# A change to a kernel

A Trainium2 kernel in Tile. Each change is traced through the code before it is run; then its result is given, and at the end why.

## The inputs

From the reference program:

~~~python
D_MODEL = 1024
BATCH = 1
SEQ = 256
DEPTH = 2
D_MIX = D_MODEL
EPS = 1e-6
D_A = D_MIX // 2
HD_A = 64
H_A = D_A // HD_A
DILATED_CFGS = ((128, 1), (512, 4), (2048, 16))
Q_BLOCK = 128
NUM_BUCKETS = 32
REL_MAX_DIST = 1024
D_B = D_MIX // 4
HD_B = 64
H_B = D_B // HD_B
MLSTM_CHUNK = 64
D_C = D_MIX - D_A - D_B
HD_C = 64
H_C = D_C // HD_C
GDN_CHUNK = 64
CONV_W = 5
_SIZES = (D_A, D_A, D_A, D_A,
          D_B, D_B, D_B, 4 * H_B, D_B, D_B,
          3 * D_C, 4 * H_C, D_C)
N_IN = sum(_SIZES)
kernel_name = 'hybrid_dilated_mlstm_gdn_encoder'
_drawn_inputs = setup_inputs
def setup_inputs(seed: int = 0) -> dict:
    key = jax.random.key(seed)
    ks = jax.random.split(key, 14)
    nrm = jax.random.normal
    x = nrm(ks[0], (BATCH, SEQ, D_MODEL), jnp.float32)
    norm_w = 1.0 + 0.02 * nrm(ks[1], (DEPTH, D_MODEL), jnp.float32)
    w_in = nrm(ks[2], (DEPTH, D_MODEL, N_IN), jnp.float32) * D_MODEL ** -0.5
    w_out = nrm(ks[3], (DEPTH, D_MIX, D_MODEL), jnp.float32) * D_MIX ** -0.5
    qk_norm_w = 1.0 + 0.02 * nrm(ks[4], (DEPTH, 2, HD_A), jnp.float32)
    rel_bias = 0.1 * nrm(ks[5], (NUM_BUCKETS, H_A), jnp.float32)
    mlstm_i_bias = 0.1 * nrm(ks[6], (DEPTH, 2, H_B), jnp.float32)
    mlstm_f_bias = 3.0 + 3.0 * jax.random.uniform(ks[7], (DEPTH, 2, H_B), jnp.float32)
    mlstm_norm_w = 1.0 + 0.02 * nrm(ks[8], (DEPTH, HD_B), jnp.float32)
    gdn_conv_w = nrm(ks[9], (DEPTH, CONV_W, 3 * D_C), jnp.float32) * CONV_W ** -0.5
    gdn_a_log = jnp.log(jax.random.uniform(ks[10], (DEPTH, 2, H_C), jnp.float32, 1.0, 16.0))
    dt = jnp.exp(jax.random.uniform(ks[11], (DEPTH, 2, H_C), jnp.float32, np.log(1e-3), np.log(1e-1)))
    gdn_dt_bias = dt + jnp.log(-jnp.expm1(-dt))
    gdn_norm_w = 1.0 + 0.02 * nrm(ks[12], (DEPTH, HD_C), jnp.float32)
    return {'x': x, 'norm_w': norm_w, 'w_in': w_in, 'w_out': w_out, 'qk_norm_w': qk_norm_w,
            'rel_bias': rel_bias, 'mlstm_i_bias': mlstm_i_bias, 'mlstm_f_bias': mlstm_f_bias,
            'mlstm_norm_w': mlstm_norm_w, 'gdn_conv_w': gdn_conv_w, 'gdn_a_log': gdn_a_log,
            'gdn_dt_bias': gdn_dt_bias, 'gdn_norm_w': gdn_norm_w}
def setup_inputs(seed=0):
    import zlib
    import numpy as np
    out = dict(_drawn_inputs(seed))
    spreads = {}
    factors = {'qk_norm_w': 8.0,
     'rel_bias': 6.601,
     'mlstm_i_bias': 8.0,
     'mlstm_norm_w': 6.281,
     'gdn_norm_w': 7.025}
    for name, (base, spread) in spreads.items():
        noise = np.random.default_rng([zlib.crc32(name.encode()), seed]).standard_normal(out[name].shape)
        drawn = base * np.exp(spread * noise) if base else spread * noise
        out[name] = __import__('jax').numpy.asarray(drawn.astype(out[name].dtype))
    for name, factor in factors.items():
        out[name] = (out[name] * factor).astype(out[name].dtype)
    return out
~~~

## The kernel

This version passes the check below.

~~~python
import numpy as np
from contextlib import ExitStack
import concourse.bass as bass
import concourse.tile as tile
from concourse import mybir
from concourse._compat import with_exitstack
F32 = mybir.dt.float32
F32R = mybir.dt.float32r
AF = mybir.ActivationFunctionType
OP = mybir.AluOpType
AX = mybir.AxisListType
DEPTH, S, DM, NCHUNK = 2, 256, 1024, 21
EPS = 1e-6
NEG = -3.0e38
SILU, SIGM, LNEXP = 0, 1, 2
CHUNK_COLS = [3344, 3600, 3856, 1536, 1792, 2832, 3088, 4128,
              2048, 2304, 2560, 0, 256, 512, 768, 1024, 1280]
C_QKV, A_Z, B_O, B_Z, C_Z, B_Q, B_K, B_V, A_Q, A_K, A_V, W_OUT = 0, 3, 5, 6, 7, 8, 9, 10, 11, 13, 15, 17
@with_exitstack
def hybrid_encoder(ctx: ExitStack, tc: tile.TileContext, I, out, dbg=None):
    nc = tc.nc
    V, A, G, T = nc.vector, nc.scalar, nc.gpsimd, nc.tensor
    pool = lambda name, bufs=1, **kw: ctx.enter_context(tc.tile_pool(name=name, bufs=bufs, **kw))
    cp = pool("consts")
    wp = pool("weights", 3)
    sb = pool("work")
    dp = pool("scratch", 1, space=bass.MemoryType.DRAM)
    pj = pool("proj", 2, space=bass.MemoryType.PSUM)
    pm = pool("mix", 4, space=bass.MemoryType.PSUM)
    pc = pool("chain", 2, space=bass.MemoryType.PSUM)
    def proj_ps(name):
        return pj.tile([128, 512], F32, tag="pj", name=name)
    def mix_ps(name):
        return pm.tile([128, 512], F32, tag="mx", name=name)
    def chain_ps(name):
        return pc.tile([128, 512], F32, tag="cx", name=name)
    phases = []
    SETS = ("silu_and_others", "sigmoid_and_others", "natural_log_exp_and_others")
    def act(phase, out, in_, func, **kw):
        if not phases or phases[-1][0] != phase:
            phases.append((phase, [A.preload_act_table_set(SETS[phase])]))
            phases.append((phase, []))
        ins = A.activation(out, in_, func, **kw)
        phases[-1][1].append(ins)
        return ins
    def const(name, shape):
        t = cp.tile(shape, F32, name=name)
        nc.sync.dma_start(t, I[name])
        return t
    xT = sb.tile([128, 8, S], F32, name="xT")
    nc.sync.dma_start(xT, I["xT"])
    nw = const("nw", [128, DEPTH, 8])
    cw = const("cw", [128, DEPTH, 6, 5])
    gcol = const("gcol", [128, DEPTH, 2])
    gsel = const("gsel", [128, 3])
    qkw = const("qkw", [128, DEPTH, 2])
    ident = const("ident", [128, 128])
    hnw = const("hnw", [128, DEPTH, 2, 64])
    indc = const("indc", [128, 4, 8])
    inda = const("inda", [128, 8, 16])
    bcc = cp.tile([8, 4, 128], F32R, name="bcc_r")
    bca = cp.tile([16, 8, 128], F32R, name="bca_r")
    for name, t in (("bcc", bcc), ("bca", bca)):
        raw = wp.tile(list(t.shape), F32, tag="wr", name=name)
        nc.sync.dma_start(raw, I[name])
        G.tensor_copy(t, raw)
    ones = cp.tile([128, 128], F32, name="ones")
    V.memset(ones, 1.0)
    eps = cp.tile([128, 1], F32, name="eps")
    V.memset(eps, EPS)
    zeros = cp.tile([128, S], F32, name="zeros")
    G.memset(zeros, 0.0)
    wq = cp.tile([128, DEPTH], F32, name="wq")
    V.tensor_tensor(wq, qkw[:, :, 0], qkw[:, :, 1], op=OP.mult)
    Tt = cp.tile([128, 2, 8, 64], F32, name="Tt")
    G.memset(Tt, 0.0)
    vb = cp.tile([128, 2, 4, 65], F32, name="vb")
    G.memset(vb[:, :, :, 64:65], 1.0)
    def split_chunk(src, name, n):
        raw = wp.tile([128, 4, n], F32, tag="wr", name=f"wr{name}")
        nc.sync.dma_start(raw, src)
        lo = wp.tile([128, 4, n], F32R, tag="wl", name=f"wl{name}")
        hi = wp.tile([128, 4, n], F32R, tag="wh", name=f"wh{name}")
        A.activation(hi, raw, AF.Copy)
        V.tensor_tensor(lo, raw, hi.bitcast(F32), op=OP.subtract)
        return hi, lo
    def project(src, name, n, out, nm, by_token, xh, xl, halves=(0, 1)):
        for i, q in enumerate(halves):
            hi, lo = split_chunk(src[:, 4 * q:4 * q + 4], f"{name}_{q}", n)
            for m in range(nm):
                ps = out[:, 256 * m:256 * m + 256]
                s = slice(128 * m, 128 * m + 128)
                for k in range(4):
                    f, e = i + m + k == 0, i == 1 and m == nm - 1 and k == 3
                    x0, x1 = xh(4 * q + k), xl(4 * q + k)
                    if by_token:
                        ops = ((x0[:, s], hi[:, k]), (x1[:, s], hi[:, k]), (x0[:, s], lo[:, k]))
                    else:
                        ops = ((hi[:, k, s], x0), (hi[:, k, s], x1), (lo[:, k, s], x0))
                    for j, (a, b) in enumerate(ops):
                        T.matmul(ps, a, b, start=f and j == 0, stop=e and j == 2, skip_group_check=True)
    def newton(r, v, tmp):
        V.tensor_tensor(tmp, r, r, op=OP.mult)
        V.scalar_tensor_tensor(tmp, tmp, -0.5, v, op0=OP.mult, op1=OP.mult)
        V.scalar_tensor_tensor(r, tmp, 1.5, r, op0=OP.add, op1=OP.mult)
    def rsqrt(r, v, tmp):
        act(LNEXP, r, v, AF.Ln)
        act(LNEXP, r, r, AF.Exp, scale=-0.5)
        newton(r, v, tmp)
    def dump(name, ap):
        if dbg and name in dbg:
            nc.sync.dma_start(dbg[name], ap)
    xh = sb.tile([128, 8, S], F32R, name="xh")
    xl = sb.tile([128, 8, S], F32R, name="xl")
    yh2 = sb.tile([128, 4, S], F32R, name="yh2")
    yl2 = sb.tile([128, 4, S], F32R, name="yl2")
    td = dp.tile([8, 128, 384], F32, name="td")
    lnm = sb.tile([128, 384], F32, tag="E", bufs=2, name="lnm")
    nc.sync.dma_start(lnm, I["lnm"])
    for h in range(8):
        t = sb.tile([128, 384], F32, tag="T", bufs=3, name=f"T{h}")
        nc.sync.dma_start(t, I["relT"][:, h])
        G.tensor_tensor(t, t, lnm, op=OP.add)
        nc.sync.dma_start(td[h], t)
    st = {}
    def x_split(l, kt):
        if kt == 0:
            st["ssq"] = mix_ps(f"ssq{l}")
        sq = sb.tile([128, S], F32, tag="sq", bufs=2, name=f"xsq{l}_{kt}")
        A.activation(xh[:, kt], xT[:, kt], AF.Copy, scale=nw[:, l, kt:kt + 1])
        V.scalar_tensor_tensor(xl[:, kt], xT[:, kt], nw[:, l, kt:kt + 1], xh[:, kt].bitcast(F32),
                               op0=OP.mult, op1=OP.subtract)
        A.activation(sq, xT[:, kt], AF.Square)
        T.matmul(st["ssq"][:, :S], ones, sq, start=kt == 0, stop=kt == 7)
    for kt in range(8):
        x_split(0, kt)
    for l in range(DEPTH):
        v = sb.tile([128, S], F32, tag="ra", name=f"v{l}")
        tmp = sb.tile([128, S], F32, tag="rd", name=f"tmp{l}")
        rb = sb.tile([128, S], F32, name=f"rb", tag="rb")
        V.tensor_scalar(v, st["ssq"][:, :S], 1.0 / DM, EPS, op0=OP.mult, op1=OP.add)
        rsqrt(rb, v, tmp)
        rc_ps = mix_ps(f"rc{l}")
        for t in range(2):
            T.matmul(rc_ps[:, t:t + 1], rb[0:1, 128 * t:128 * t + 128], ones[0:1, 0:1], start=True, stop=True)
        rc = sb.tile([128, 2], F32, tag="rc", name=f"rcs{l}")
        V.tensor_copy(rc, rc_ps[:, 0:2])
        dump(f"rb{l}", rb)
        def proj(c, fin, by_token):
            ps = proj_ps(f"p{l}_{c}")
            project(I["W"][l, c], f"{l}_{c}", 256, ps, 2, by_token, lambda k: xh[:, k], lambda k: xl[:, k])
            for m in range(2):
                fin(m, ps[:, 256 * m:256 * m + 256])
        projT = lambda c, fin: proj(c, fin, False)
        projM = lambda c, fin: proj(c, fin, True)
        cv = sb.tile([128, 6, S], F32, tag="cv", name=f"cv{l}")
        cin = sb.tile([128, 6, S + 4], F32, tag="x6", name=f"cin{l}")
        G.memset(cin[:, :, 0:2], 0.0)
        G.memset(cin[:, :, S + 2:S + 4], 0.0)
        for c in range(3):
            def fin(m, ps, c=c):
                m += 2 * c
                V.tensor_tensor(cin[:, m, 2:S + 2], ps, rb, op=OP.mult)
                V.tensor_scalar(cv[:, m], cin[:, m, 0:S], cw[:, l, m, 0:1], None, op0=OP.mult)
                for j in range(1, 5):
                    V.scalar_tensor_tensor(cv[:, m], cin[:, m, j:j + S], cw[:, l, m, j:j + 1], cv[:, m],
                                           op0=OP.mult, op1=OP.add)
            projT(C_QKV + c, fin)
            act(SILU, cv[:, 2 * c:2 * c + 2], cv[:, 2 * c:2 * c + 2], AF.Silu)
        ps = proj_ps(f"pG{l}")[:, :S]
        project(I["WG"][l], f"g{l}", 128, ps, 1, False, lambda k: xh[:, k], lambda k: xl[:, k])
        gy = sb.tile([128, S], F32, tag="rg", name=f"gy{l}")
        V.tensor_tensor(gy, ps, rb, op=OP.mult)
        za = sb.tile([128, 4, S], F32, tag="za", name=f"za{l}")
        for c in range(2):
            def fin(m, ps, c=c):
                m += 2 * c
                V.tensor_tensor(za[:, m], ps, rb, op=OP.mult)
            projT(A_Z + c, fin)
            act(SILU, za[:, 2 * c:2 * c + 2], za[:, 2 * c:2 * c + 2], AF.Silu)
        zbc = sb.tile([128, 2, 2, 256], F32, tag="zbc", name=f"zbc{l}")
        for j, c in ((0, B_Z), (1, C_Z)):
            def fin(t, ps, j=j):
                act(SILU, zbc[:, j, t], ps, AF.Silu, scale=rc[:, t:t + 1])
                z4 = zbc[:, j, t].rearrange("p (h d) -> p h d", d=64)
                G.tensor_tensor(z4, z4, hnw[:, l, j][:, None, :].to_broadcast([128, 4, 64]), op=OP.mult)
            projM(c, fin)
        so = sb.tile([128, 2, 256], F32, tag="so", name=f"so{l}")
        def fin(t, ps):
            act(SIGM, so[:, t], ps, AF.Sigmoid, scale=rc[:, t:t + 1])
        projM(B_O, fin)
        dump(f"cv{l}", cv)
        dump(f"za{l}", za)
        ec = sb.tile([128, 1], F32, tag="ec", name=f"ec{l}")
        sp = sb.tile([128, S], F32, tag="rs", name=f"sp{l}")
        V.tensor_scalar(gy, gy, gcol[:, l, 0:1], gsel[:, 0:1], op0=OP.add, op1=OP.mult)
        act(LNEXP, sp, gy, AF.Abs)
        act(LNEXP, sp, sp, AF.Exp, scale=-1.0)
        act(LNEXP, sp, sp, AF.Ln, bias=1.0)
        act(LNEXP, ec, gcol[:, l, 1:2], AF.Exp)
        V.scalar_tensor_tensor(sp, gy, 0.0, sp, op0=OP.max, op1=OP.add)
        lg = sb.tile([64, S], F32, tag="ra", name=f"lg{l}")
        cum = sb.tile([64, S], F32, tag="cum", name=f"cum{l}")
        dd = sb.tile([64, S], F32, tag="rd", name=f"dd{l}")
        mm = sb.tile([64, S], F32, tag="mm", name=f"mm{l}")
        rt = sb.tile([128, S], F32, tag="rt", name=f"rt{l}")
        V.tensor_scalar(lg, sp[0:64], ec[0:64], -1.0, op0=OP.mult, op1=OP.mult)
        V.tensor_scalar(gy[64:128], gy[64:128], gsel[64:128, 1:2], None, op0=OP.mult)
        V.scalar_tensor_tensor(dd, sp[64:128], gsel[64:128, 2:3], gy[64:128], op0=OP.mult, op1=OP.add)
        def scan(o, i, op):
            V.tensor_tensor_scan(o[0:32], zeros[0:32], i[0:32], 0.0, OP.add, op)
            V.tensor_tensor_scan(o[32:64, ::-1], zeros[32:64], i[32:64, ::-1], 0.0, OP.add, op)
        scan(cum, lg, OP.add)
        V.tensor_tensor(rt[0:64], dd, cum, op=OP.subtract)
        scan(mm, rt, OP.max)
        V.tensor_tensor(rt[64:128], mm, cum, op=OP.add)
        rows = dp.tile([16, 2, 128], F32, tag="rows", name=f"rows{l}")
        bcg = sb.tile([128, 8, S], F32, tag="u8a", name=f"bcg{l}")
        bcm = sb.tile([128, 8, S], F32, tag="u8b", name=f"bcm{l}")
        for d in range(2):
            for t in range(2):
                ts = slice(128 * t, 128 * t + 128)
                nc.sync.dma_start(rows[8 + 4 * d:12 + 4 * d, 1 - t], cum[32 * d + 4:32 * d + 8, ts])
        nc.sync.dma_start(bcg, rows[8:16].rearrange("r a b -> (r a b)").partition_broadcast(128))
        for d in range(2):
            for t in range(2):
                ts = slice(128 * t, 128 * t + 128)
                nc.sync.dma_start(rows[4 * d:4 * d + 4, 1 - t], mm[32 * d:32 * d + 4, ts])
        nc.sync.dma_start(bcm, rows[0:8].rearrange("r a b -> (r a b)").partition_broadcast(128))
        ps = chain_ps(f"rt{l}")
        for t in range(2):
            T.transpose(ps[:, 128 * t:128 * t + 128], rt[:, 128 * t:128 * t + 128], ident)
        col = sb.tile([128, 2, 128], F32, tag="col", name=f"col{l}")
        V.tensor_copy(col, ps[:, 0:256].rearrange("p (t c) -> p t c", t=2))
        dump(f"rt{l}", rt)
        ss = chain_ps(f"ssc{l}")[0:8, :S]
        for c in range(2):
            sq = sb.tile([128, 2, S], F32, tag="sq2", bufs=2, name=f"csq{l}_{c}")
            act(LNEXP, sq, cv[:, 2 * c:2 * c + 2], AF.Square)
            for m in range(2):
                T.matmul(ss, indc[:, 2 * c + m], sq[:, m], start=c + m == 0, stop=c + m == 2)
        def rows_split(n, r):
            h = sb.tile([16, S], F32R, tag="rowh", name=f"rh{n}{l}")
            w = sb.tile([16, S], F32R, tag="rowl", name=f"rl{n}{l}")
            k = r.shape[0]
            V.tensor_copy(h[:k], r)
            V.tensor_tensor(w[:k], r, h[:k].bitcast(F32), op=OP.subtract)
            return h[:k], w[:k]
        v8 = sb.tile([16, S], F32, tag="ra", name=f"vc{l}")
        r8 = sb.tile([16, S], F32, tag="rg", name=f"rcc{l}")
        t8 = sb.tile([16, S], F32, tag="rd", name=f"tc{l}")
        V.tensor_scalar(v8[:8], ss, EPS, None, op0=OP.add)
        rsqrt(r8[:8], v8[:8], t8[:8])
        rh, rl = rows_split("c", r8[:8])
        for m in range(4):
            ps = chain_ps(f"bcc{l}_{m}")[:, :S]
            T.matmul(ps, bcc[:, m], rh, start=True, stop=False)
            T.matmul(ps, bcc[:, m], rl, start=False, stop=True)
            V.tensor_tensor(cv[:, m], cv[:, m], ps, op=OP.mult)
        ps = chain_ps(f"vT{l}")
        for t in range(2):
            for m in range(2):
                T.transpose(ps[:, 256 * t + 128 * m:256 * t + 128 * m + 128],
                            cv[:, 4 + m, 128 * t:128 * t + 128], ident)
        vv = sb.tile([128, 2, 256], F32, tag="vv", name=f"vv{l}")
        V.tensor_copy(vv[0:64], ps[0:64].rearrange("p (t c) -> p t c", t=2))
        A.activation(vv[64:128, 0], ps[64:128, 256:512], AF.Copy)
        A.activation(vv[64:128, 1], ps[64:128, 0:256], AF.Copy)
        def decay(d, h, r, cidx, sub):
            e = sb.tile([128, 384], F32, tag="E", bufs=2, name=f"E{l}_{d}{h}{sub}")
            ops = (OP.subtract, OP.max) if sub else (OP.add, OP.min)
            b = (bcm if sub else bcg)[:, r]
            for o, i, t in (((0, 256), (0, 256), 0), ((256, 384), (0, 128), 1)) if d == 0 else \
                    (((0, 128), (128, 256), 0), ((128, 384), (0, 256), 1)):
                V.tensor_scalar(e[:, o[0]:o[1]], b[:, i[0]:i[1]], col[:, t, cidx:cidx + 1], 0.0,
                                op0=ops[0], op1=ops[1])
            act(LNEXP, e, e, AF.Exp, scale=-1.0 if sub else 1.0)
            dg = e[:, 128:384] if d == 0 else e[:, 0:256]
            sg = 1 if d == 0 else -1
            G.affine_select(dg, dg, [[0, 2], [sg, 128]], OP.is_ge, 0.0, base=0, channel_multiplier=-sg)
            return e
        def gram(name, ks, qs, ps):
            for n, (s, t) in enumerate(((0, 1), (0, 0), (1, 1), (1, 0))):
                T.matmul(ps[:, 128 * n:128 * n + 128], ks[:, 128 * s:128 * s + 128],
                         qs[:, 128 * t:128 * t + 128], start=True, stop=True)
            return ps
        Mt = sb.tile([128, 8, 384], F32, tag="Mt", name=f"Mt{l}")
        At = sb.tile([128, 8, 384], F32, tag="At", name=f"At{l}")
        for h in range(4):
            hp = slice(64 * (h % 2), 64 * (h % 2) + 64)
            q, k = cv[hp, h // 2], cv[hp, 2 + h // 2]
            kk = gram(f"kk{l}_{h}", k, k, chain_ps(f"kk{l}_{h}"))
            qk = gram(f"qk{l}_{h}", k, q, chain_ps(f"qk{l}_{h}"))
            for d in range(2):
                e = decay(d, h, 4 * d + h, 32 * d + 4 + h, False)
                w = slice(128 * d, 128 * d + 384)
                V.tensor_tensor(Mt[:, 4 * d + h], kk[:, w], e, op=OP.mult)
                V.tensor_tensor(At[:, 4 * d + h], qk[:, w], e, op=OP.mult)
        dump(f"Mt{l}", Mt)
        dump(f"At{l}", At)
        cn = sb.tile([128, 4, 2, 32], F32, tag="cn", name=f"cn{l}")
        xd = dp.tile([4, 16, 32, 32], F32, tag="xd", name=f"xd{l}")
        yd = dp.tile([4, 16, 32, 32], F32, tag="yd", name=f"yd{l}")
        for g in range(4):
            gs = slice(32 * g, 32 * g + 32)
            for h in range(4):
                V.transpose(cn[gs, h], Mt[gs, h, 128:384].rearrange("p (t c) -> p t c", t=2)[:, :, gs])
            nc.sync.dma_start(xd[g, 0:8].rearrange("b r c -> r b c"), cn[gs].rearrange("p h t c -> p (h t) c"))
            for t in range(2):
                nc.sync.dma_start(xd[g, 8 + t:16:2].rearrange("b r c -> r b c"),
                                  Mt[gs, 4:8, 128 * t + 32 * g:128 * t + 32 * g + 32])
        X = sb.tile([64, 32, 32], F32, tag="x6", name=f"X{l}")
        Y = sb.tile([64, 32, 32], F32, tag="y4", name=f"Y{l}")
        lt = sb.tile([64, 16 * 16], F32, tag="lt", name=f"lt{l}")
        nc.sync.dma_start(X, xd.rearrange("g b r c -> (g b) r c"))
        G.memset(Y, 0.0)
        G.memset(Y.rearrange("p r c -> p (r c)")[:, 0:1024:33], 1.0)
        for j in range(31):
            a, b = 31 - j, j + 1
            t = lt[:, :a * b].rearrange("p (a b) -> p a b", b=b)
            V.tensor_tensor(t, X[:, j + 1:32, j:j + 1].to_broadcast([64, a, b]),
                            Y[:, j:j + 1, 0:b].to_broadcast([64, a, b]), op=OP.mult)
            V.tensor_tensor(Y[:, j + 1:32, 0:b], Y[:, j + 1:32, 0:b], t, op=OP.subtract)
        nc.sync.dma_start(yd.rearrange("g b r c -> (g b) r c"), Y)
        cy = sb.tile([128, 16, 32], F32, tag="cy", name=f"cy{l}")
        cyt = sb.tile([128, 8, 32], F32, tag="cyt", name=f"cyt{l}")
        for g in range(4):
            gs, hs = slice(32 * g, 32 * g + 32), slice(32 * (g % 2), 32 * (g % 2) + 32)
            nc.sync.dma_start(cy[gs], yd[g].rearrange("b r c -> r b c"))
            nc.sync.dma_start(Tt[gs, 1, :, hs], yd[g, 8:16].rearrange("b r c -> r b c"))
            V.transpose(Tt[gs, 0, :, hs], cy[gs, 0:8])
        V.transpose(cyt, cy[:, 8:16])
        def off(d, b, h, t):
            if d == 0:
                return Mt[64 * b:64 * b + 32, h, 128 + 128 * t + 64 * b + 32:128 + 128 * t + 64 * b + 64]
            return Mt[64 * b + 32:64 * b + 64, 4 + h, 128 * t + 64 * b:128 * t + 64 * b + 32]
        gp = chain_ps(f"gp{l}")
        for h in range(4):
            for t in range(2):
                n = 2 * h + t
                for b in range(2):
                    u, w = slice(64 * b, 64 * b + 32), slice(64 * b + 32, 64 * b + 64)
                    T.matmul(gp[w, 32 * n:32 * n + 32], off(0, b, h, t), cy[u, n], start=True, stop=True)
                    T.matmul(gp[u, 32 * n:32 * n + 32], off(1, b, h, t), cyt[w, n], start=True, stop=True)
        gsb = sb.tile([128, 8, 32], F32, tag="gsb", name=f"gsb{l}")
        V.tensor_copy(gsb, gp[:, 0:256].rearrange("p (n c) -> p n c", n=8))
        gp = chain_ps(f"gp2{l}")
        for n in range(8):
            for b in range(2):
                u, w = slice(64 * b, 64 * b + 32), slice(64 * b + 32, 64 * b + 64)
                T.matmul(gp[u, 32 * n:32 * n + 32], gsb[w, n], Tt[w, 0, n, 32:64], start=True, stop=True)
                T.matmul(gp[w, 32 * n:32 * n + 32], gsb[u, n], Tt[u, 1, n, 0:32], start=True, stop=True)
        gv = gp[:, 0:256].rearrange("p (n c) -> p n c", n=8)
        for b in range(2):
            u, w = slice(64 * b, 64 * b + 32), slice(64 * b + 32, 64 * b + 64)
            V.tensor_scalar(Tt[u, 0, :, 32:64], gv[u], -1.0, None, op0=OP.mult)
            V.tensor_scalar(Tt[w, 1, :, 0:32], gv[w], -1.0, None, op0=OP.mult)
        dump(f"Tt{l}", Tt)
        W = sb.tile([128, 2, 2, 256], F32, tag="W", name=f"W{l}")
        for n in range(4):
            slot = (0, 1, 1, 0)[n]
            blk = (n, 3 - n)
            if n:
                ps = chain_ps(f"sub{l}_{n}")
                for d in range(2):
                    t, b = divmod(blk[d], 2)
                    rows_ = slice(64 * b, 64 * b + 64)
                    full, half = (t == 1, b == 1) if d == 0 else (t == 0, b == 0)
                    for h in range(4):
                        o = ps[rows_, 64 * h:64 * h + 64]
                        hs = slice(64 * h, 64 * h + 64)
                        m = Mt[:, 4 * d + h]
                        if full:
                            base = 0 if d == 0 else 256
                            T.matmul(o, m[:, base + 64 * b:base + 64 * b + 64], W[:, d, 1 - t, hs],
                                     start=True, stop=not half)
                        if half:
                            src = slice(64 * (1 - b), 64 * (1 - b) + 64)
                            base = (128 + 128 * t if d == 0 else 128 * t) + 64 * b
                            T.matmul(o, m[src, base:base + 64], W[src, d, t, hs], start=not full, stop=True)
                R = sb.tile([128, 256], F32, tag="R", bufs=2, name=f"R{l}_{n}")
                V.tensor_tensor(R, vv[:, slot], ps[:, 0:256], op=OP.subtract)
            else:
                R = vv[:, slot]
            ps = chain_ps(f"wn{l}_{n}")
            for d in range(2):
                t, b = divmod(blk[d], 2)
                rows_ = slice(64 * b, 64 * b + 64)
                for h in range(4):
                    hs = slice(64 * h, 64 * h + 64)
                    T.matmul(ps[rows_, hs], Tt[rows_, d, 2 * h + t, :], R[rows_, hs], start=True, stop=True)
            for d in range(2):
                t, b = divmod(blk[d], 2)
                rows_ = slice(64 * b, 64 * b + 64)
                (V.tensor_copy if d else A.copy)(W[rows_, d, t], ps[rows_, 0:256])
        ops = chain_ps(f"oc{l}")
        for t in range(2):
            terms = ((0, 0, 1), (1, 0, 0), (1, 1, 2)) if t == 0 else ((0, 0, 0), (0, 1, 2), (1, 1, 1))
            for h in range(4):
                for i, (d, s, blkc) in enumerate(terms):
                    T.matmul(ops[:, 256 * t + 64 * h:256 * t + 64 * h + 64],
                             At[:, 4 * d + h, 128 * blkc:128 * blkc + 128], W[:, d, s, 64 * h:64 * h + 64],
                             start=i == 0, stop=i == 2)
        def head_norm(name, src, z, y):
            sq = y
            sm = sb.tile([128, 3, 8], F32, tag="smh" + name, name=f"{name}sm{l}")
            act(LNEXP, sq, src, AF.Square)
            V.tensor_reduce(sm[:, 0], sq, axis=AX.X, op=OP.add)
            V.tensor_scalar(sm[:, 0], sm[:, 0], 1.0 / 64, EPS, op0=OP.mult, op1=OP.add)
            rsqrt(sm[:, 1], sm[:, 0], sm[:, 2])
            for i in range(8):
                V.scalar_tensor_tensor(y[:, i], src[:, i], sm[:, 1, i:i + 1], z[:, i], op0=OP.mult, op1=OP.mult)
        def to_y(name, y, k0):
            ps = (chain_ps if name == "c" else mix_ps)(f"{name}T{l}")
            for m in range(2):
                for t in range(2):
                    T.transpose(ps[:, 256 * m + 128 * t:256 * m + 128 * t + 128],
                                y[:, 4 * t + 2 * m:4 * t + 2 * m + 2].rearrange("p a d -> p (a d)"), ident)
            pv = ps.rearrange("p (m t) -> p m t", m=2)
            A.activation(yh2[:, k0:k0 + 2], pv, AF.Copy)
            V.tensor_tensor(yl2[:, k0:k0 + 2], pv, yh2[:, k0:k0 + 2].bitcast(F32), op=OP.subtract)
        yc = sb.tile([128, 8, 64], F32, tag="yc", name=f"yc{l}")
        head_norm("c", ops.rearrange("p (g d) -> p g d", d=64),
                  zbc[:, 1].rearrange("p t (h d) -> p (t h) d", d=64), yc)
        to_y("c", yc, 2)
        dump(f"yc{l}", yc)
        bqk = sb.tile([128, 4, S], F32, tag="cv", name=f"bqk{l}")
        bq, bk = bqk[:, 0:2], bqk[:, 2:4]
        def fin(m, ps):
            V.scalar_tensor_tensor(bq[:, m], ps, 0.125, rb, op0=OP.mult, op1=OP.mult)
        projT(B_Q, fin)
        def fin(m, ps):
            V.tensor_tensor(bk[:, m], ps, rb, op=OP.mult)
        projT(B_K, fin)
        def fin(t, ps):
            A.activation(vb[:, t, :, 0:64], ps.rearrange("p (h d) -> p h d", d=64), AF.Copy, scale=rc[:, t:t + 1])
        projM(B_V, fin)
        em = sb.tile([128, 2, 2, 4], F32, tag="em", name=f"em{l}")
        for d in range(2):
            act(LNEXP, em[:, d], col[:, :, 64 + 32 * d:68 + 32 * d], AF.Exp, scale=-1.0)
        hb = sb.tile([128, 2, 4, 64], F32, tag="hb", name=f"hb{l}")
        rd = sb.tile([128, 2, 2, 2, 2], F32, tag="rd_", name=f"rd{l}")
        for p in range(2):
            sc = {}
            for j in range(2):
                h = 2 * p + j
                hp = slice(64 * j, 64 * j + 64)
                ps = gram(f"bs{l}_{h}", bk[hp, p], bq[hp, p], mix_ps(f"bs{l}_{h}"))
                for d in range(2):
                    e = decay(d, h, 4 * d + h, 32 * d + h, True)
                    s_ = sb.tile([128, 384], F32, tag="sc", bufs=5, name=f"sc{l}_{d}{h}")
                    V.tensor_tensor(s_, ps[:, 128 * d:128 * d + 384], e, op=OP.mult)
                    sc[d, j] = s_
            for d in range(2):
                ps = mix_ps(f"bn{l}_{p}{d}")
                for t in range(2):
                    terms = (((0, 1),), ((0, 0), (1, 2)))[t] if d == 0 else (((0, 0), (1, 2)), ((1, 1),))[t]
                    for j in range(2):
                        c0 = 65 * (2 * t + j)
                        for i, (s, blkc) in enumerate(terms):
                            T.matmul(ps[:, c0:c0 + 65], sc[d, j][:, 128 * blkc:128 * blkc + 128],
                                     vb[:, s, 2 * p + j], start=i == 0, stop=i == len(terms) - 1)
                nd = ps[:, 0:260].rearrange("p (t h e) -> p t h e", t=2, e=65)
                r_ = rd[:, p, d]
                A.activation(r_, nd[:, :, :, 64], AF.Abs)
                V.tensor_tensor(r_, r_, em[:, d, :, 2 * p:2 * p + 2], op=OP.max)
                V.reciprocal(r_, r_)
                for t in range(2):
                    for j in range(2):
                        o = hb[:, t, 2 * p + j]
                        if d == 0:
                            V.tensor_scalar(o, nd[:, t, j, 0:64], r_[:, t, j:j + 1], None, op0=OP.mult)
                        else:
                            V.scalar_tensor_tensor(o, nd[:, t, j, 0:64], r_[:, t, j:j + 1], o,
                                                   op0=OP.mult, op1=OP.add)
        V.tensor_tensor(hb, hb, so.rearrange("p t (h d) -> p t h d", d=64), op=OP.mult)
        yb = sb.tile([128, 8, 64], F32, tag="yb", name=f"yb{l}")
        head_norm("b", hb.rearrange("p t h d -> p (t h) d"),
                  zbc[:, 0].rearrange("p t (h d) -> p (t h) d", d=64), yb)
        to_y("b", yb, 0)
        dump(f"yb{l}", yb)
        qka = sb.tile([128, 8, S], F32, tag="u8a", name=f"qka{l}")
        qa, ka = qka[:, 0:4], qka[:, 4:8]
        ss = mix_ps(f"ssa{l}")[0:16, :S]
        for c in range(4):
            def fin(m, ps, c=c):
                m += 2 * c
                dst = (qa, ka)[m // 4][:, m % 4]
                A.activation(dst, ps, AF.Copy)
                sq = sb.tile([128, S], F32, tag="sq", bufs=2, name=f"asq{l}_{m}")
                A.activation(sq, ps, AF.Square)
                T.matmul(ss, inda[:, m], sq, start=m == 0, stop=m == 7)
            projT(A_Q + c, fin)
        v16 = sb.tile([16, S], F32, tag="ra", name=f"va{l}")
        r16 = sb.tile([16, S], F32, tag="rg", name=f"ra{l}")
        t16 = sb.tile([16, S], F32, tag="rd", name=f"ta{l}")
        V.scalar_tensor_tensor(v16, ss, 1.0 / 64, rb[0:16], op0=OP.mult, op1=OP.mult)
        V.tensor_tensor(v16, v16, rb[0:16], op=OP.mult)
        V.tensor_scalar(v16, v16, EPS, None, op0=OP.add)
        rsqrt(r16, v16, t16)
        V.tensor_tensor(r16, r16, rb[0:16], op=OP.mult)
        rh, rl = rows_split("a", r16)
        for m in range(8):
            ps = mix_ps(f"bca{l}_{m}")[:, :S]
            T.matmul(ps, bca[:, m], rh, start=True, stop=False)
            T.matmul(ps, bca[:, m], rl, start=False, stop=True)
            if m < 4:
                V.scalar_tensor_tensor(qa[:, m], qa[:, m], wq[:, l:l + 1], ps, op0=OP.mult, op1=OP.mult)
            else:
                V.tensor_tensor(ka[:, m - 4], ka[:, m - 4], ps, op=OP.mult)
        va = sb.tile([128, 2, 512], F32, tag="u8b", name=f"vas{l}")
        for c in range(2):
            def fin(t, ps, c=c):
                A.activation(va[:, t, 256 * c:256 * c + 256], ps, AF.Copy, scale=rc[:, t:t + 1])
            projM(A_V + c, fin)
        yhl = sb.tile([128, 2, 4, S], F32R, tag="Mt", name=f"yhl{l}")
        pt2 = sb.tile([128, 2, 2, S], F32, tag="x6", name=f"pt2{l}")
        pT2 = sb.tile([128, 2, 2, S], F32, tag="y4", name=f"pT2{l}")
        for m in range(4):
            yp = mix_ps(f"ya{l}_{m}")[:, :S]
            for hh in range(2):
                h = 2 * m + hh
                hp = slice(64 * hh, 64 * hh + 64)
                ps = mix_ps(f"as{l}_{h}").rearrange("p (a b) -> p a b", a=2)
                for t in range(2):
                    T.matmul(ps[:, t], qa[hp, m, 128 * t:128 * t + 128], ka[hp, m], start=True, stop=True)
                pt, pT = pt2[:, h % 2], pT2[:, h % 2]
                th = sb.tile([128, 384], F32, tag="T", bufs=3, name=f"T{l}_{h}")
                nc.sync.dma_start(th, td[h])
                sm = sb.tile([128, 4, 2], F32, tag="sm", bufs=2, name=f"sm{l}_{h}")
                for t in range(2):
                    V.tensor_tensor_reduce(pt[:, t], ps[:, t], th[:, 128 * (1 - t):128 * (1 - t) + 256],
                                           1.0, NEG, OP.add, OP.max, sm[:, 0, t:t + 1])
                V.tensor_scalar(sm[:, 1], sm[:, 0], -1.0, None, op0=OP.mult)
                for t in range(2):
                    act(LNEXP, pt[:, t], pt[:, t], AF.Exp, bias=sm[:, 1, t:t + 1], accum_out=sm[:, 2, t:t + 1])
                V.reciprocal(sm[:, 3], sm[:, 2])
                dg = sb.tile([128, 2, 128], F32, tag="dg", bufs=2, name=f"dg{l}_{h}")
                for t in range(2):
                    V.tensor_scalar(dg[:, t], ident, sm[:, 3, t:t + 1], None, op0=OP.mult)
                ps = mix_ps(f"ap{l}_{h}").rearrange("p (a b) -> p a b", a=2)
                for t in range(2):
                    for kt in range(2):
                        T.matmul(ps[:, kt, 128 * t:128 * t + 128], pt[:, t, 128 * kt:128 * kt + 128], dg[:, t],
                                 start=True, stop=True)
                A.activation(pT, ps, AF.Copy)
                for kt in range(2):
                    T.matmul(yp[hp], va[:, kt, 64 * h:64 * h + 64], pT[:, kt], start=kt == 0, stop=kt == 1)
            y = sb.tile([128, S], F32, tag="ya", bufs=2, name=f"y{l}_{m}")
            V.tensor_tensor(y, yp, za[:, m], op=OP.mult)
            A.activation(yhl[:, 0, m], y, AF.Copy)
            V.tensor_tensor(yhl[:, 1, m], y, yhl[:, 0, m].bitcast(F32), op=OP.subtract)
            dump(f"ya{l}_{m}", y)
        for c in range(4):
            po = proj_ps(f"po{l}_{c}")
            project(I["W"][l, W_OUT + c], f"{l}_{W_OUT + c}", 256, po, 2, False,
                    lambda k: yhl[:, 0, k] if k < 4 else yh2[:, k - 4],
                    lambda k: yhl[:, 1, k] if k < 4 else yl2[:, k - 4], (1, 0))
            for m in range(2):
                kt = 2 * c + m
                ps = po[:, 256 * m:256 * m + 256]
                V.tensor_tensor(xT[:, kt], xT[:, kt], ps, op=OP.add)
                if l + 1 < DEPTH:
                    x_split(l + 1, kt)
            if l + 1 == DEPTH:
                nc.sync.dma_start(out[:, 2 * c:2 * c + 2], xT[:, 2 * c:2 * c + 2])
    for (_, a), (_, b) in zip(phases, phases[1:]):
        for j in b:
            for i in a:
                tc.add_manual_dep(j.ins if hasattr(j, "ins") else j, (i.ins if hasattr(i, "ins") else i).name,
                                  mybir.DependencyInfo(mybir.DependencyClass.NoSync, mybir.DependencyReason.DATA),
                                  reason="activation tables in phases")
def _bucket(rel):
    n = np.abs(rel)
    large = 8 + (np.log(np.maximum(n, 1) / 8) / np.log(1024 / 8) * 8).astype(np.int32)
    return (rel > 0).astype(np.int32) * 16 + np.where(n < 8, n, np.minimum(large, 15))
def _layout(x, norm_w, w_in, w_out, qk_norm_w, rel_bias, mlstm_i_bias, mlstm_f_bias, mlstm_norm_w,
            gdn_conv_w, gdn_a_log, gdn_dt_bias, gdn_norm_w):
    f = np.float32
    c = np.ascontiguousarray
    o = {}
    o["xT"] = c(x[0].T.reshape(8, 128, S).transpose(1, 0, 2))
    o["nw"] = c(norm_w.reshape(DEPTH, 8, 128).transpose(2, 0, 1))
    o["cw"] = c(gdn_conv_w.reshape(DEPTH, 5, 6, 128).transpose(3, 0, 2, 1))
    o["qkw"] = c(np.concatenate([qk_norm_w, qk_norm_w], -1).transpose(2, 0, 1))
    o["hnw"] = c(np.broadcast_to(np.stack([mlstm_norm_w, gdn_norm_w], 1), (128, DEPTH, 2, 64)))
    W = np.empty((DEPTH, NCHUNK, 128, 8, 256), f)
    for i, k in enumerate(CHUNK_COLS):
        W[:, i] = w_in[:, :, k:k + 256].reshape(DEPTH, 8, 128, 256).transpose(0, 2, 1, 3)
    for i in range(4):
        W[:, W_OUT + i] = w_out[:, :, 256 * i:256 * i + 256].reshape(DEPTH, 8, 128, 256).transpose(0, 2, 1, 3)
    o["W"] = W
    WG = np.zeros((DEPTH, 128, 8, 128), f)
    gcol = np.zeros((128, DEPTH, 2), f)
    gsel = np.zeros((128, 3), f)
    gsel[:, 0] = 1
    for d in range(2):
        for r, base, bias in ((32 * d, 2816 + 8 + 4 * d, mlstm_f_bias), (32 * d + 4, 4112 + 4 * d, gdn_dt_bias),
                              (64 + 32 * d, 2816 + 4 * d, mlstm_i_bias), (68 + 32 * d, 4112 + 8 + 4 * d, None)):
            WG[:, :, :, r:r + 4] = w_in[:, :, base:base + 4].reshape(DEPTH, 8, 128, 4).transpose(0, 2, 1, 3)
            if bias is not None:
                gcol[r:r + 4, :, 0] = bias[:, d].T
        gcol[32 * d + 4:32 * d + 8, :, 1] = gdn_a_log[:, d].T
        gsel[32 * d:32 * d + 4, 0] = -1
        gsel[68 + 32 * d:72 + 32 * d, 0] = -1
        gsel[64 + 32 * d:68 + 32 * d, 1] = 1
        gsel[68 + 32 * d:72 + 32 * d, 2] = -1
    o["WG"], o["gcol"], o["gsel"] = WG, gcol, gsel
    o["ident"] = np.eye(128, dtype=f)
    half = (np.arange(128) // 64)
    indc, bcc = np.zeros((128, 4, 8), f), np.zeros((8, 4, 128), f)
    inda, bca = np.zeros((128, 8, 16), f), np.zeros((16, 8, 128), f)
    for m in range(4):
        indc[np.arange(128), m, 2 * m + half] = 1
        bcc[2 * m + half, m, np.arange(128)] = 0.125 if m < 2 else 1.0
    for m in range(8):
        inda[np.arange(128), m, 2 * m + half] = 1
        bca[2 * m + half, m, np.arange(128)] = 0.125 if m < 4 else 1.0
    o["indc"], o["bcc"], o["inda"], o["bca"] = indc, bcc, inda, bca
    off = np.arange(384)[None, :] - 128 - np.arange(128)[:, None]
    o["relT"] = c(rel_bias[_bucket(off)].transpose(0, 2, 1))
    m = ((np.abs(off) <= 64).astype(int) + ((off % 4 == 0) & (np.abs(off) <= 256))
         + ((off % 16 == 0) & (np.abs(off) <= 1024)))
    o["lnm"] = np.where(m > 0, np.log(np.maximum(m, 1)), -1e30).astype(f)
    return o
def build(nc, arrays, dbg=None, sim=True):
    I = {k: nc.dram_tensor("in_" + k, a.shape, mybir.dt.from_np(a.dtype), kind="ExternalInput").ap()
         for k, a in arrays.items()}
    out = nc.dram_tensor("out_0", (128, 8, S), F32, kind="ExternalOutput").ap()
    D = {k: nc.dram_tensor("dbg_" + k, s, F32, kind="ExternalOutput").ap() for k, s in (dbg or {}).items()}
    with tile.TileContext(nc, schedule_with_timeline_sim=True) as tc:
        hybrid_encoder(tc, I, out, D)
def kernel(**inputs):
    import concourse.bacc as bacc
    from concourse.bass_utils import run_bass_kernel_spmd
    arrays = _layout(**{k: np.asarray(v) for k, v in inputs.items()})
    nc = bacc.Bacc("TRN2", target_bir_lowering=False, num_devices=1)
    build(nc, arrays)
    r = run_bass_kernel_spmd(nc, [{"in_" + k: a for k, a in arrays.items()}], core_ids=[0])
    y = r.results[0]["out_0"]
    return np.ascontiguousarray(y.transpose(1, 0, 2).reshape(DM, S).T)[None]
~~~

## The check

Each version is built for the chip and then run in the instruction-level simulator with its race detector on. The run must end, and the outputs must be finite and agree with the reference within bounds. A version can fail by a data race, a semaphore race, a deadlock, NaN or inf, wrong values, a read of memory that it has not written, or a refusal by the build. The simulator fills memory that was never written with NaN and refuses most reads of bytes that still belong to an earlier tile. Tile gives a tile its slot at its first write; tiles of one tag take their slots in the order in which the code first writes them, while other ready work may be reordered; a deadlock over slots is found when the kernel is built. The race detector takes semaphore waits and drains, with what follows from them, as order. Queue order serves between TensorE's matmuls and transposes, except in the row-tile case below; on another engine it does not order a compute instruction's write after an earlier compute instruction's read, whatever the distance. It also counts as data races, when nothing orders them, two engines on one PSUM bank and 32-partition quadrant, reads included; two matmuls from different row tiles of one tiling mode into one bank and quadrant; and two Pool instructions in which different Q7 cores both read or both write the same 16 partitions, the cores being counted from each operand's start partition. A wait on an engine's compute instruction covers its earlier compute instructions. Most reads of SBUF or PSUM bytes last written under another tensor's name are refused, padding included.

## Change 1, to the kernel above

~~~diff
--- before.py
+++ after.py
@@ -52,26 +52,24 @@
     nw = const("nw", [128, DEPTH, 8])
     cw = const("cw", [128, DEPTH, 6, 5])
     gcol = const("gcol", [128, DEPTH, 2])
-    gsel = const("gsel", [128, 3])
+    gsel = const("gsel", [128, 4])
     qkw = const("qkw", [128, DEPTH, 2])
     ident = const("ident", [128, 128])
     hnw = const("hnw", [128, DEPTH, 2, 64])
     indc = const("indc", [128, 4, 8])
     inda = const("inda", [128, 8, 16])
-    bcc = cp.tile([8, 4, 128], F32R, name="bcc_r")
-    bca = cp.tile([16, 8, 128], F32R, name="bca_r")
-    for name, t in (("bcc", bcc), ("bca", bca)):
-        raw = wp.tile(list(t.shape), F32, tag="wr", name=name)
-        nc.sync.dma_start(raw, I[name])
-        G.tensor_copy(t, raw)
+    spread = cp.tile([16, 8, 128], F32R, name="spread_r")
+    raw = wp.tile([16, 8, 128], F32, tag="wr", name="spread")
+    nc.sync.dma_start(raw, I["spread"])
+    G.tensor_copy(spread, raw)
     ones = cp.tile([128, 128], F32, name="ones")
     V.memset(ones, 1.0)
     eps = cp.tile([128, 1], F32, name="eps")
     V.memset(eps, EPS)
-    zeros = cp.tile([128, S], F32, name="zeros")
-    G.memset(zeros, 0.0)
+    zero = cp.tile([64, 1], F32, name="zero")
+    G.memset(zero, 0.0)
     wq = cp.tile([128, DEPTH], F32, name="wq")
-    V.tensor_tensor(wq, qkw[:, :, 0], qkw[:, :, 1], op=OP.mult)
+    V.scalar_tensor_tensor(wq, qkw[:, :, 0], 0.125, qkw[:, :, 1], op0=OP.mult, op1=OP.mult)
     Tt = cp.tile([128, 2, 8, 64], F32, name="Tt")
     G.memset(Tt, 0.0)
     vb = cp.tile([128, 2, 4, 65], F32, name="vb")
@@ -115,7 +113,7 @@
     yh2 = sb.tile([128, 4, S], F32R, name="yh2")
     yl2 = sb.tile([128, 4, S], F32R, name="yl2")
     td = dp.tile([8, 128, 384], F32, name="td")
-    lnm = sb.tile([128, 384], F32, tag="E", bufs=2, name="lnm")
+    lnm = sb.tile([128, 384], F32, tag="E", bufs=3, name="lnm")
     nc.sync.dma_start(lnm, I["lnm"])
     for h in range(8):
         t = sb.tile([128, 384], F32, tag="T", bufs=3, name=f"T{h}")
@@ -208,8 +206,8 @@
         V.tensor_scalar(gy[64:128], gy[64:128], gsel[64:128, 1:2], None, op0=OP.mult)
         V.scalar_tensor_tensor(dd, sp[64:128], gsel[64:128, 2:3], gy[64:128], op0=OP.mult, op1=OP.add)
         def scan(o, i, op):
-            V.tensor_tensor_scan(o[0:32], zeros[0:32], i[0:32], 0.0, OP.add, op)
-            V.tensor_tensor_scan(o[32:64, ::-1], zeros[32:64], i[32:64, ::-1], 0.0, OP.add, op)
+            V.tensor_tensor_scan(o[0:32], zero[0:32].to_broadcast([32, S]), i[0:32], 0.0, OP.add, op)
+            V.tensor_tensor_scan(o[32:64, ::-1], zero[32:64].to_broadcast([32, S]), i[32:64, ::-1], 0.0, OP.add, op)
         scan(cum, lg, OP.add)
         V.tensor_tensor(rt[0:64], dd, cum, op=OP.subtract)
         scan(mm, rt, OP.max)
@@ -235,7 +233,7 @@
         dump(f"rt{l}", rt)
         ss = chain_ps(f"ssc{l}")[0:8, :S]
         for c in range(2):
-            sq = sb.tile([128, 2, S], F32, tag="sq2", bufs=2, name=f"csq{l}_{c}")
+            sq = sb.tile([128, 2, S], F32, tag="sq2", name=f"csq{l}_{c}")
             act(LNEXP, sq, cv[:, 2 * c:2 * c + 2], AF.Square)
             for m in range(2):
                 T.matmul(ss, indc[:, 2 * c + m], sq[:, m], start=c + m == 0, stop=c + m == 2)
@@ -251,11 +249,12 @@
         t8 = sb.tile([16, S], F32, tag="rd", name=f"tc{l}")
         V.tensor_scalar(v8[:8], ss, EPS, None, op0=OP.add)
         rsqrt(r8[:8], v8[:8], t8[:8])
+        V.tensor_scalar(r8[:8], r8[:8], gsel[:8, 3:4], None, op0=OP.mult)
         rh, rl = rows_split("c", r8[:8])
         for m in range(4):
             ps = chain_ps(f"bcc{l}_{m}")[:, :S]
-            T.matmul(ps, bcc[:, m], rh, start=True, stop=False)
-            T.matmul(ps, bcc[:, m], rl, start=False, stop=True)
+            T.matmul(ps, spread[:8, m], rh, start=True, stop=False)
+            T.matmul(ps, spread[:8, m], rl, start=False, stop=True)
             V.tensor_tensor(cv[:, m], cv[:, m], ps, op=OP.mult)
         ps = chain_ps(f"vT{l}")
         for t in range(2):
@@ -267,14 +266,12 @@
         A.activation(vv[64:128, 0], ps[64:128, 256:512], AF.Copy)
         A.activation(vv[64:128, 1], ps[64:128, 0:256], AF.Copy)
         def decay(d, h, r, cidx, sub):
-            e = sb.tile([128, 384], F32, tag="E", bufs=2, name=f"E{l}_{d}{h}{sub}")
-            ops = (OP.subtract, OP.max) if sub else (OP.add, OP.min)
+            e = sb.tile([128, 384], F32, tag="E", bufs=3, name=f"E{l}_{d}{h}{sub}")
             b = (bcm if sub else bcg)[:, r]
             for o, i, t in (((0, 256), (0, 256), 0), ((256, 384), (0, 128), 1)) if d == 0 else \
                     (((0, 128), (128, 256), 0), ((128, 384), (0, 256), 1)):
-                V.tensor_scalar(e[:, o[0]:o[1]], b[:, i[0]:i[1]], col[:, t, cidx:cidx + 1], 0.0,
-                                op0=ops[0], op1=ops[1])
-            act(LNEXP, e, e, AF.Exp, scale=-1.0 if sub else 1.0)
+                act(LNEXP, e[:, o[0]:o[1]], b[:, i[0]:i[1]], AF.Exp, scale=-1.0 if sub else 1.0,
+                    bias=col[:, t, cidx:cidx + 1])
             dg = e[:, 128:384] if d == 0 else e[:, 0:256]
             sg = 1 if d == 0 else -1
             G.affine_select(dg, dg, [[0, 2], [sg, 128]], OP.is_ge, 0.0, base=0, channel_multiplier=-sg)
@@ -298,20 +295,19 @@
                 V.tensor_tensor(At[:, 4 * d + h], qk[:, w], e, op=OP.mult)
         dump(f"Mt{l}", Mt)
         dump(f"At{l}", At)
-        cn = sb.tile([128, 4, 2, 32], F32, tag="cn", name=f"cn{l}")
+        cn = sb.tile([128, 4, 2, 32], F32, tag="l1", name=f"cn{l}")
         xd = dp.tile([4, 16, 32, 32], F32, tag="xd", name=f"xd{l}")
         yd = dp.tile([4, 16, 32, 32], F32, tag="yd", name=f"yd{l}")
         for g in range(4):
             gs = slice(32 * g, 32 * g + 32)
-            for h in range(4):
-                V.transpose(cn[gs, h], Mt[gs, h, 128:384].rearrange("p (t c) -> p t c", t=2)[:, :, gs])
+            V.transpose(cn[gs], Mt[gs, 0:4, 128:384].rearrange("p h (t c) -> p h t c", t=2)[:, :, :, gs])
             nc.sync.dma_start(xd[g, 0:8].rearrange("b r c -> r b c"), cn[gs].rearrange("p h t c -> p (h t) c"))
             for t in range(2):
                 nc.sync.dma_start(xd[g, 8 + t:16:2].rearrange("b r c -> r b c"),
                                   Mt[gs, 4:8, 128 * t + 32 * g:128 * t + 32 * g + 32])
         X = sb.tile([64, 32, 32], F32, tag="x6", name=f"X{l}")
         Y = sb.tile([64, 32, 32], F32, tag="y4", name=f"Y{l}")
-        lt = sb.tile([64, 16 * 16], F32, tag="lt", name=f"lt{l}")
+        lt = sb.tile([64, 16 * 16], F32, tag="l1", name=f"lt{l}")
         nc.sync.dma_start(X, xd.rearrange("g b r c -> (g b) r c"))
         G.memset(Y, 0.0)
         G.memset(Y.rearrange("p r c -> p (r c)")[:, 0:1024:33], 1.0)
@@ -342,7 +338,7 @@
                     u, w = slice(64 * b, 64 * b + 32), slice(64 * b + 32, 64 * b + 64)
                     T.matmul(gp[w, 32 * n:32 * n + 32], off(0, b, h, t), cy[u, n], start=True, stop=True)
                     T.matmul(gp[u, 32 * n:32 * n + 32], off(1, b, h, t), cyt[w, n], start=True, stop=True)
-        gsb = sb.tile([128, 8, 32], F32, tag="gsb", name=f"gsb{l}")
+        gsb = sb.tile([128, 8, 32], F32, tag="l1", name=f"gsb{l}")
         V.tensor_copy(gsb, gp[:, 0:256].rearrange("p (n c) -> p n c", n=8))
         gp = chain_ps(f"gp2{l}")
         for n in range(8):
@@ -502,8 +498,8 @@
         rh, rl = rows_split("a", r16)
         for m in range(8):
             ps = mix_ps(f"bca{l}_{m}")[:, :S]
-            T.matmul(ps, bca[:, m], rh, start=True, stop=False)
-            T.matmul(ps, bca[:, m], rl, start=False, stop=True)
+            T.matmul(ps, spread[:, m], rh, start=True, stop=False)
+            T.matmul(ps, spread[:, m], rl, start=False, stop=True)
             if m < 4:
                 V.scalar_tensor_tensor(qa[:, m], qa[:, m], wq[:, l:l + 1], ps, op0=OP.mult, op1=OP.mult)
             else:
@@ -514,8 +510,8 @@
                 A.activation(va[:, t, 256 * c:256 * c + 256], ps, AF.Copy, scale=rc[:, t:t + 1])
             projM(A_V + c, fin)
         yhl = sb.tile([128, 2, 4, S], F32R, tag="Mt", name=f"yhl{l}")
-        pt2 = sb.tile([128, 2, 2, S], F32, tag="x6", name=f"pt2{l}")
-        pT2 = sb.tile([128, 2, 2, S], F32, tag="y4", name=f"pT2{l}")
+        pt2 = sb.tile([128, 3, 2, S], F32, tag="x6", name=f"pt2{l}")
+        pT2 = sb.tile([128, 3, 2, S], F32, tag="y4", name=f"pT2{l}")
         for m in range(4):
             yp = mix_ps(f"ya{l}_{m}")[:, :S]
             for hh in range(2):
@@ -524,10 +520,10 @@
                 ps = mix_ps(f"as{l}_{h}").rearrange("p (a b) -> p a b", a=2)
                 for t in range(2):
                     T.matmul(ps[:, t], qa[hp, m, 128 * t:128 * t + 128], ka[hp, m], start=True, stop=True)
-                pt, pT = pt2[:, h % 2], pT2[:, h % 2]
+                pt, pT = pt2[:, h % 3], pT2[:, h % 3]
                 th = sb.tile([128, 384], F32, tag="T", bufs=3, name=f"T{l}_{h}")
                 nc.sync.dma_start(th, td[h])
-                sm = sb.tile([128, 4, 2], F32, tag="sm", bufs=2, name=f"sm{l}_{h}")
+                sm = sb.tile([128, 4, 2], F32, tag="sm", bufs=3, name=f"sm{l}_{h}")
                 for t in range(2):
                     V.tensor_tensor_reduce(pt[:, t], ps[:, t], th[:, 128 * (1 - t):128 * (1 - t) + 256],
                                            1.0, NEG, OP.add, OP.max, sm[:, 0, t:t + 1])
@@ -535,9 +531,9 @@
                 for t in range(2):
                     act(LNEXP, pt[:, t], pt[:, t], AF.Exp, bias=sm[:, 1, t:t + 1], accum_out=sm[:, 2, t:t + 1])
                 V.reciprocal(sm[:, 3], sm[:, 2])
-                dg = sb.tile([128, 2, 128], F32, tag="dg", bufs=2, name=f"dg{l}_{h}")
-                for t in range(2):
-                    V.tensor_scalar(dg[:, t], ident, sm[:, 3, t:t + 1], None, op0=OP.mult)
+                dg = sb.tile([128, 2, 128], F32, tag="dg", bufs=3, name=f"dg{l}_{h}")
+                for t in range(2):
+                    G.tensor_scalar(dg[:, t], ident, sm[:, 3, t:t + 1], None, op0=OP.mult)
                 ps = mix_ps(f"ap{l}_{h}").rearrange("p (a b) -> p a b", a=2)
                 for t in range(2):
                     for kt in range(2):
@@ -592,7 +588,9 @@
     o["W"] = W
     WG = np.zeros((DEPTH, 128, 8, 128), f)
     gcol = np.zeros((128, DEPTH, 2), f)
-    gsel = np.zeros((128, 3), f)
+    gsel = np.zeros((128, 4), f)
+    gsel[:, 3] = 1
+    gsel[:4, 3] = 0.125
     gsel[:, 0] = 1
     for d in range(2):
         for r, base, bias in ((32 * d, 2816 + 8 + 4 * d, mlstm_f_bias), (32 * d + 4, 4112 + 4 * d, gdn_dt_bias),
@@ -608,15 +606,11 @@
     o["WG"], o["gcol"], o["gsel"] = WG, gcol, gsel
     o["ident"] = np.eye(128, dtype=f)
     half = (np.arange(128) // 64)
-    indc, bcc = np.zeros((128, 4, 8), f), np.zeros((8, 4, 128), f)
-    inda, bca = np.zeros((128, 8, 16), f), np.zeros((16, 8, 128), f)
-    for m in range(4):
-        indc[np.arange(128), m, 2 * m + half] = 1
-        bcc[2 * m + half, m, np.arange(128)] = 0.125 if m < 2 else 1.0
+    inda, spread = np.zeros((128, 8, 16), f), np.zeros((16, 8, 128), f)
     for m in range(8):
         inda[np.arange(128), m, 2 * m + half] = 1
-        bca[2 * m + half, m, np.arange(128)] = 0.125 if m < 4 else 1.0
-    o["indc"], o["bcc"], o["inda"], o["bca"] = indc, bcc, inda, bca
+        spread[2 * m + half, m, np.arange(128)] = 1
+    o["indc"], o["inda"], o["spread"] = c(inda[:, :4, :8]), inda, spread
     off = np.arange(384)[None, :] - 128 - np.arange(128)[:, None]
     o["relT"] = c(rel_bias[_bucket(off)].transpose(0, 2, 1))
     m = ((np.abs(off) <= 64).astype(int) + ((off % 4 == 0) & (np.abs(off) <= 256))
~~~

### Trace

1. The hunks in order.
- `gsel` grows to [128, 4]; `bcc` and `bca` become one F32R `spread` [16, 8, 128], staged through tag "wr".
- `zeros` [128, S] becomes `zero` [64, 1]; `wq` takes the factor 0.125.
- Tag "E" goes from 2 to 3 bufs (`lnm`, `e`).
- `scan` reads `zero` broadcast along the free dim.
- Tag "sq2" drops to the pool's one buf.
- `r8[:8]` is scaled by `gsel[:8, 3:4]`; the "bcc" matmuls read `spread[:8, m]`.
- `decay` loses the VectorE clamp; ScalarE computes `Exp` from `b` with `bias=col[...]`.
- `cn`, `lt`, `gsb` share tag "l1"; four transposes per group become one.
- The "bca" matmuls read `spread[:, m]`.
- `pt2`, `pT2` get three slices indexed `h % 3`; "sm" and "dg" get 3 bufs; the `dg` scaling moves to GpSimd.
- The host builds `gsel[:, 3]`, `spread`, and `indc` as a slice of `inda`.

2. The 0.125 factors. Old `bcc` held 0.125 for m < 2, that is rows 2m + half = 0..3. New `gsel[:4, 3] = 0.125` scales exactly those rows of `r8`, and rows 4..7 by 1. `spread[:8, m]` for m = 0..3 has ones at rows 2m + half ≤ 7, inside the slice. Old `bca` held 0.125 for m < 4, the `qa` branch, which is the only reader of `wq`; `ka` takes plain `ps`. `inda[:, :4, :8]` equals the old `indc`. A power of two scales exactly, so these values match. `G.tensor_copy(spread, raw)` writes all 16 partitions before the first matmul reads them.

3. The scan. `zero[0:32]` pairs with `i[0:32]` and `zero[32:64]` with `i[32:64]`, so both SBUF inputs start in the same quadrant; `G.memset(zero, 0.0)` writes all 64 partitions. The added value is still 0. The Trainium skill does not say whether a scan accepts a step-0 input.

4. `decay`, the arithmetic. The Trainium skill, "ScalarE: Activation LUTs", states that an activation computes func(scale·in + bias).
- `sub=False`, old: exp(min(b + col, 0)). New: exp(b + col), with no clamp.
- `sub=True`, old: exp(−max(b − col, 0)) = exp(min(col − b, 0)). New: exp(−b + col). The sign agrees; the clamp is gone.
On kept entries the exponent is at or near ≤ 0, so the values agree there. The question: can an entry that is masked later overflow first?

5. Which entries are masked. For d = 0, `rows[..., 1 - t]` swaps halves, so `b[:, 0:128]` is tokens 128..255 and `b[:, 128:256]` is tokens 0..127. Then `e[:, 0:128]` is keys 0..127 against queries 128..255 (all causal), `e[:, 128:256]` is tile 0 against itself, and `e[:, 256:384]` is tile 1 against itself. `dg = e[:, 128:384]` keeps column − partition ≥ 0. For d = 1, `e[:, 0:128]` and `e[:, 128:256]` are the diagonal blocks, `dg = e[:, 0:256]`, and `e[:, 256:384]` is keys of tile 1 against queries of tile 0, valid in reverse. The masked entries are the off-side triangles of the diagonal blocks, at key-to-query distance up to 127. `act` runs over them before `G.affine_select`.

6. The size of the GDN exponent. For rows 32d + 4 + h, `lg = -exp(a_log) * softplus(gy + dt_bias)`, `cum` is its running sum, and `rt = dd - cum` with `dd = -softplus(-beta_logit)`, about −0.8 on average. The exponent for query i and key j is cum_i − cum_j + dd_j. With j after i (d = 0) it equals A·Σ softplus over the tokens between them, plus dd_j, which is positive. A is uniform in [1, 16]. The normalised projection has unit variance, so mean softplus(z + dt_bias) ≈ dt·e^0.5 = 1.65·dt for small dt, a little less at dt = 0.1. Over 127 tokens the sum is about 200·A·dt. fp32 `Exp` overflows above 88.7, so A·dt above about 0.45 suffices.
- A = 8, dt = 0.01: 16, finite.
- A = 12, dt = 0.05: about 120, inf.
The threshold needs dt > 0.45/A, possible for A > 4.5. With dt log-uniform over ln 100 = 4.6, the chance is ln(0.222·A)/4.6: 0.12 at A = 8, 0.21 at A = 12, 0.275 at A = 16. Averaged over A it is about 0.13 per head. There are 2 × 2 × 4 = 16 heads: 1 − 0.87^16 ≈ 0.89. The drawn values are not printed, so this is a likelihood and not a certainty.

7. The mLSTM exponent is rt_j − mm_i. Here −cum grows by softplus(−f) per token, with f bias in [3, 6]: at most about 0.08 × 127 ≈ 10, plus an input gate of a few units. It stays finite.

8. What becomes of the inf. `G.affine_select(dg, dg, ..., OP.is_ge, 0.0, ...)` fills 0.0 where the test fails; it selects and does not multiply, so the inf is replaced before `V.tensor_tensor(Mt[...], kk[:, w], e, op=OP.mult)`. The outputs can therefore stay finite. The inf is still written to `e` by ScalarE and read as input by GpSimd. The check lists NaN or inf as a failure; its text does not say whether a value in flight counts, and the removed `OP.min` with 0.0 was the only line that kept `e` finite.

9. Tag "l1", one slot of 1024 bytes (`cn` 4·2·32·4, `lt` 256·4, `gsb` 8·32·4). `cn` is last read by the DMAs to `xd`; `lt` is first written after `X` is loaded from `xd`. `lt` is last read at j = 30; `gsb` is written from `gp`, which depends on `Y`. `lt[:, :a * b]` is written before it is read at each j (31, 256, 31 elements at j = 0, 15, 30). The next layer's `cn` follows the "gp2" reads. No cycle forms.

10. The merged transpose. Input `Mt[gs, 0:4, 128:384]` becomes [32, 4, 2, 32], matching `cn[gs]`: eight 32×32 blocks in (h, t) order, as before.

11. "sq2" with one buf: the c = 1 square waits for the two c = 0 matmuls, which need only `indc` and the first square. The group into `ss` stays open across the wait, with no other matmul on that bank.

12. `pt2`, `pT2`: 3·2·256·4 = 6144 bytes. "x6" already holds `cin` at 6240; "y4" grows from 4096 by 2048. Heads 0, 3, 6 use slice 0, head 7 slice 1, each written before it is read. Per-partition change: +2048 (y4), +1536 (E), +1024 (dg), +32 (sm), −992 (zeros), −2048 (bcc), −2048 (sq2), −2048 (l1): net negative.

13. GpSimd `dg`: `ident`, `sm`, `dg` are all SBUF and start at partition 0, so each Q7 core touches the same 16 partitions in every instruction. The two writes hit disjoint columns and read nothing the other wrote. In `decay`, ScalarE reads `bcg`, `bcm`, `col` in SBUF only, and the `act` calls stay in the LNEXP phase.

14. Weighing. Scales, slots, space and engine moves close. The open fault is the lost clamp: an inf in `e` from the first overflowing GDN head is likely at about 0.89, independent of schedule. The mask may hide it from the outputs, which leaves a real chance of a pass. A build refusal of the broadcast scan input or the 4-D transpose is possible but unsupported by the printed lines. The forecast is inf on the way, in `decay` with `sub=False`.

Verdict before the run: it produces NaN or inf (chance of passing: 30 in 100).

### Result

The version produced NaN or inf.

~~~text
NonfiniteError: dt.float32@bcg0_821_set+1408:[[2048, 128], [1, 128]]_acted has 2260 nonfinite elements, 13.7939453125%
~~~

## Trying a fix

Steps 6 and 8 found it. Offset 1408 in `bcg0` is 5·256 + 128 with 128 columns: `r` = 5, so d = 1, h = 1, first piece, a diagonal block. 2260 of 16384 elements make 13.79 %. The clamp must precede `Exp`; the same line serves `sub=True`.

~~~diff
--- before.py
+++ after.py
@@ -271,6 +271,7 @@
             for o, i, t in (((0, 256), (0, 256), 0), ((256, 384), (0, 128), 1)) if d == 0 else \
                     (((0, 128), (128, 256), 0), ((128, 384), (0, 256), 1)):
-                act(LNEXP, e[:, o[0]:o[1]], b[:, i[0]:i[1]], AF.Exp, scale=-1.0 if sub else 1.0,
-                    bias=col[:, t, cidx:cidx + 1])
+                V.tensor_scalar(e[:, o[0]:o[1]], b[:, i[0]:i[1]], col[:, t, cidx:cidx + 1], 0.0,
+                                op0=OP.subtract if sub else OP.add, op1=OP.max if sub else OP.min)
+            act(LNEXP, e, e, AF.Exp, scale=-1.0 if sub else 1.0)
             dg = e[:, 128:384] if d == 0 else e[:, 0:256]
             sg = 1 if d == 0 else -1
~~~

Every exponent is now at most 0 before `Exp`, so `e` lies between 0 and 1 in both branches, masked entries included. No tile changes size; tag "E" keeps its three slots, and all 384 columns are written before `act` reads them. What stays untested lies after `decay`: the merged transpose into `cn`, tag "l1" and the GpSimd `dg` scaling. Steps 9, 10 and 13 hold on recount, so a second fault is unlikely. Chance of passing: 88 in 100.

The patched version passed the check.

The run confirms the diagnosis and the restored clamp; the merged transpose, tag "l1" and the GpSimd `dg` also pass in it (the patched version was not run on a chip). The list of what stayed untested after `decay` was too short: the "bca" matmuls on `spread[:, m]`, the 0.125 in `wq`, the three slices of `pt2` and `pT2` and the third "sm" and "dg" slots lie there too, and they pass in the same run. The patch cures the fault. It gives up the bias folded into `Exp` in both branches, though no run tested `sub=True` unclamped. "The clamp must precede `Exp`" is too strong: filling the masked exponents for a result of 0 before `Exp` would also do.

## Why change 1 failed

The deciding rule comes from the message: a nonfinite activation result (likely what `_acted` denotes) stops the run, before `G.affine_select` masks it. The original kernel was protected by `OP.min` with 0.0 ahead of `Exp`.

Likely only the checker objects: by the code the overflowing entries lie in `dg` and are filled with 0.0 before any multiply. On a chip this was not run.

The trace in hindsight. Steps 4, 5 and 6 decided it, and they hold on the lost clamp, the masked triangles and the overflow for `sub=False`. One clause of step 6 reads too broadly: "plus dd_j, which is positive". dd_j = −softplus(...) is negative, and the exponent is positive only where the sum outweighs it. That leaves the overflow estimate over 127 tokens unchanged.

Step 6 rested on an estimate over unprinted draws; the message shows that an overflow does occur. Step 8's doubt is settled: an inf in flight fails the check. Its claim that `affine_select` replaces an inf was not run.

The patched version keeps the broadcast scan input, the merged transpose, tag "l1" and the GpSimd `dg`, so the build and the simulator accept them. Step 7's finite unclamped mLSTM exponent stays untested, because the patched version clamps that branch too. The trace named no second fault, and the runs showed none.

To carry over. When a change folds a clamp-then-`Exp` pair into one activation with a bias, bound the exponent over every entry that the activation computes, including those masked afterwards. This check refuses an inf at the activation itself.
